# A change to a kernel

A Trainium2 kernel in Tile. Each change is traced through the code before it is run; then its result is given, and at the end why.

## The inputs

From the reference program:

~~~python
D_MODEL = 1024
BATCH = 1
SEQ = 256
DEPTH = 1
N_META = 16
CHUNK = 128
Q_BLOCK = 128
PAD = CHUNK - N_META
D_SSD = 2 * D_MODEL
SSD_HEAD_DIM = 64
H_SSD = D_SSD // SSD_HEAD_DIM
SSD_GROUPS = 4
D_STATE = 128
CONV_K = 4
CONV_DIM = D_SSD + 2 * SSD_GROUPS * D_STATE
H_ATT = 16
ATT_HEAD_DIM = 64
D_ATT = H_ATT * ATT_HEAD_DIM
N_COLS = D_SSD + CONV_DIM + H_SSD + D_ATT + 3 * D_ATT + H_ATT + 2 * D_MODEL
EPS = 1e-6
DEPTH_2 = 2
CONV_CH = 512
N_HEADS = 8
HEAD_DIM = 64
ATTN_CH = N_HEADS * HEAD_DIM
D_MIX = CONV_CH + ATTN_CH
D_IN = 2 * CONV_CH + 3 * ATTN_CH
CONV_K_2 = 31
GRID_W = 64
WIN_R = 8
WIN_C = 16
Q_CB = 16
N_CB = GRID_W // Q_CB
BAND_C = Q_CB + WIN_C
D_FF = 2816
N_EXPERTS = 8
TOP_K = 2
D_FF_EXPERT = 3584
MOE_BLK = 128
N_DENSE = (DEPTH_2 + 1) // 2
N_MOE = DEPTH_2 // 2
D_PLE = 256
LN_EPS = 1e-5
DEEPNORM_ALPHA = (2.0 * DEPTH_2) ** 0.25
DEEPNORM_BETA = (8.0 * DEPTH_2) ** -0.25
_drawn_inputs = setup_inputs
def setup_inputs(seed=0):
    out = dict(first_inputs(seed))
    for name, value in second_inputs(seed + 1).items():
        if name != "x":
            out[name + "_2"] = value
    return out
def setup_inputs(seed=0):
    import zlib
    import numpy as np
    out = dict(_drawn_inputs(seed))
    spreads = {}
    factors = {'b_in_2': 5.729,
     'conv_b_2': 5.953,
     'conv_ln_g_2': 7.331,
     'conv_ln_b_2': 14.11,
     'rpb_2': 64.0,
     'ple_gate_b_2': 25.535,
     'b_out_2': 3.403}
    for name, (base, spread) in spreads.items():
        noise = np.random.default_rng([zlib.crc32(name.encode()), seed]).standard_normal(out[name].shape)
        drawn = base * np.exp(spread * noise) if base else spread * noise
        out[name] = __import__('jax').numpy.asarray(drawn.astype(out[name].dtype))
    for name, factor in factors.items():
        out[name] = (out[name] * factor).astype(out[name].dtype)
    return out
~~~

## The kernel

This version passes the check below. Parts that the changes do not touch are left out, as marked.

~~~python
from contextlib import ExitStack
import numpy as np
import concourse.bass as bass
import concourse.tile as tile
from concourse import mybir
F32 = mybir.dt.float32
F32R = mybir.dt.float32r
BF16 = mybir.dt.bfloat16
I32 = mybir.dt.int32
AF = mybir.ActivationFunctionType
OP = mybir.AluOpType
AX = mybir.AxisListType
PSUM = bass.MemoryType.PSUM
P = 128
D = 1024
NT = 2
KD = 8
META = 16
TALL = META + NT * P
# ... lines 20 to 30 left out
NE = 8
FE = 3584
NJ = FE // 512
# ... lines 34 to 49 left out
def _stream1(w_in, w_ps, w_pa, w_out):
# ... lines 51 to 65 left out
    for j in range(4):
        u += _cols(w_in[:, O_G + D + 256 * j:O_G + D + 256 * (j + 1)])
# ... lines 68 to 70 left out
def _stream_mix(w, wo, pw, pg):
    u = _rows(pw, D)
# ... lines 73 to 87 left out
def _stream_moe(w1, w3, w2):
    out = np.empty((NE, 6 * NJ, P, UNIT), np.float32)
    for e in range(NE):
        for j in range(NJ):
            c = slice(512 * j, 512 * j + 512)
# ... lines 93 to 95 left out
def _consts():
    i = np.arange(P)
    ident = np.eye(P)
# ... lines 99 to 105 left out
    return np.concatenate([ident, tri, stri, caus, sgn, iota, less], 1).astype(np.float32)
_, C_TRI, C_STRI, C_CAUS, C_SGN, C_IOTA, C_LESS = 0, 128, 256, 384, 512, 513, 641
# ... lines 108 to 118 left out
def _host(i):
# ... lines 120 to 122 left out
    a["x"] = g["x"].reshape(NT, P, D)
# ... lines 124 to 138 left out
    for l in range(2):
# ... lines 140 to 142 left out
        a["cols2"].append(np.concatenate(
            [_per_part(g["b_in_2"][l])] + [_per_part(g["conv_w_2"][l][t]) for t in range(31)]
            + [_per_part(g[n][l]) for n in ("conv_b_2", "conv_ln_g_2", "conv_ln_b_2")], 1))
        a["rows2"].append(np.stack([g[n][l] for n in ("b_out_2", "ln1_g_2", "ln1_b_2", "ple_gate_b_2",
                                                     "ln2_g_2", "ln2_b_2")]))
        t = np.pad(g["rpb_2"][l], ((0, 0), (0, 0), (0, 1)), constant_values=NEG)[:, dr, dc].reshape(4, 2, NT, P, NT * P)
        a["rpb"].append(t.transpose(0, 3, 1, 2, 4).reshape(4, P, 1024))
        a["pT"].append(_kt(np.ascontiguousarray(g["p_2"][l, 0].T)))
# ... lines 151 to 153 left out
    a["wm"] = _stream_moe(g["moe_w1_2"][0], g["moe_w3_2"][0], g["moe_w2_2"][0])
    a["wr"] = np.concatenate([_flat(_kt(g["w_router_2"][0])), _per_part(g["ln2_g_2"][1]), _per_part(g["ln2_b_2"][1])], 1)
    return a
R_PRE, R_SSD, R_POST, R_AL = 0, 1024, 3072, 4096
def _steps(order):
    return [(e, order[:i].count(e)) for i, e in enumerate(order)]
def _moe_order(steps):
    out = []
    for i in range(len(steps) + 1):
        if i < len(steps):
            out += [(steps[i][0], 6 * steps[i][1] + t) for t in ((0, 2, 1, 3) if steps[i][0] in TURNS else range(4))]
        if i:
# ... lines 166 to 172 stand in the diff
FIXED = [e for e, _ in _moe_order(STEPS)].index(4)
class Unit:
    def __init__(self, raw, parts, width):
        self.raw = raw.rearrange("p (k c) -> p k c", c=width)
        self.parts = [[t.rearrange("p (k c) -> p k c", c=width) for t in p] for p in parts]
        self.n = UNIT // width
    def __call__(self, k, c=slice(None)):
        i, k = divmod(k, self.n // len(self.parts))
        return [t[:, k, c] for t in self.parts[i]]
class Kern:
    def __init__(self, tc, ctx, A, nring=(4, 3)):
# ... lines 184 to 190 left out
        self.ps = ctx.enter_context(tc.tile_pool(name="ps", bufs=1, space=PSUM))
        self.hold = ctx.enter_context(ExitStack())
        self.x1 = self.hold.enter_context(tc.tile_pool(name="hold", bufs=1, side="right")).tile([P, NT, D], F32, name="ha")
# ... lines 194 to 197 left out
        if "wm" in A:
            self.srcs += [(A["wm"][0, u], e in WIDE) for e, u in _moe_order(STEPS)[:FIXED]]
    def load_ident(self):
        self.cst = self.const.tile([P, N_CONST], F32, name="cst")
        self.nc.scalar.dma_start(self.cst[:, :P], self.A["consts"][:, :P])
        self.ident = self.cst[:, :P]
    def load_consts(self):
# ... lines 205 to 212 left out
        nc.vector.tensor_copy(self.identb, self.ident)
        self.nidentb = self.const.tile([P, P], BF16, name="nidentb")
        nc.vector.tensor_scalar(self.nidentb, self.ident, -1.0, None, op0=OP.mult)
# ... lines 216 to 219 left out
    def bank(self, shape, name):
        return self.ps.tile(shape, F32, name=name, bufs=2 if name == "tp" else 3)
    def prepare(self, src, split=True):
        nc = self.nc
        raw = self.next_of(self.raws).tile([P, UNIT], F32, name="raw")
        nc.sync.dma_start(raw, src)
        out, w = [], UNIT // HALVES
        for i in range(HALVES if split else 0):
# ... lines 228 to 231 left out
            nc.scalar.copy(hi, x)
            nc.vector.tensor_sub(lo, x, hi.bitcast(F32))
            out.append((hi, lo))
        return raw, out
    def next_of(self, pools):
        pools.append(pools.pop(0))
        return pools[-1]
    def rows_unit(self, width):
        while self.srcs and len(self.ready) <= self.ahead:
            self.ready.append(self.prepare(*self.srcs.pop(0)))
        return Unit(*self.ready.pop(0), width)
# ... lines 243 to 249 left out
    def f_out(self, out, w, c, x, t0, t1):
        n = w.n
        for k in range(n):
            if w.parts:
                self.mm3(out, *w(k, slice(c, c + P)),
# ... lines 255 to 257 left out
    def t_out(self, outs, w, k0, x, t0, kall):
        n = w.n
        for tb in range(NT):
            for k in range(n):
                kk = k0 + k
                s = slice(t0 + tb * P, t0 + (tb + 1) * P)
                self.mm3(outs[tb], x[0][:, kk, s], x[1][:, kk, s], *w(k),
                         kk == 0, kk == kall - 1)
    def t_jobs(self, jobs, x, t0=0):
        for tb in range(NT):
            s = slice(t0 + tb * P, t0 + (tb + 1) * P)
            for outs, w, ks in jobs:
                for k, kk, start, stop in ks:
                    if w.parts:
                        self.mm3(outs[tb], x[0][:, kk, s], x[1][:, kk, s], *w(k), start, stop)
                    else:
                        self.nc.tensor.matmul(outs[tb], x[2][:, kk, s], w.raw[:, k], start=start, stop=stop)
    def split(self, hi, lo, src):
        self.nc.scalar.copy(hi, src)
# ... lines 277 to 296 left out
    def row(self, pool, src, off, n, name, bufs=None, eng=None):
# ... lines 298 to 311 left out
    def first_block(self):
        tc, nc, A = self.tc, self.nc, self.A
        with ExitStack() as ctx:
            ph = ctx.enter_context(tc.tile_pool(name="b1", bufs=1))
            u = (ph.tile([P, KD, TALL], F32R, name="uhi"), ph.tile([P, KD, TALL], F32R, name="ulo"))
# ... lines 317 to 324 left out
            with tc.tile_pool(name="ssd", bufs=1, side="right") as sp:
                af = self.x1.rearrange("p a b -> p (a b)").rearrange("p (k t) -> p k t", t=NT * P)
                with tc.tile_pool(name="att", bufs=1) as ap:
                    for g in range(5):
                        new = self.b1_qkv(ap, g, u) if g < 4 else self.b1_xbc(sp, 0, u)
                        if g:
                            self.b1_att(ap, g - 1, *old, af)
                        old = new
# ... lines 333 to 338 left out
                for g in range(4):
# ... lines 340 to 343 left out
                    self.b1_ssd(sp, g, parts.pop(g), zw, y)
            self.rowp = self.hold.enter_context(tc.tile_pool(name="rows", bufs=1, side="right"))
# ... lines 346 to 348 left out
            with tc.tile_pool(name="mrg", bufs=1, side="right") as mp:
                return self.b1_merge(mp, yp, u, y, af, p1)
    def b1_gate(self, j, half, u, dst):
        w = self.cols_unit()
        for e in range(2):
            m = 8 * half + 2 * j + e
            acc = self.bank([P, NT * P], "acc")
            self.f_out(acc, w, e * P, u, META, TALL)
            self.nc.scalar.activation(dst[e], acc, AF.Tanh, scale=0.5, bias=self.hgb[:, m:m + 1])
    def b1_norm(self, u, others):
        tc, nc, A = self.tc, self.nc, self.A
        with tc.tile_pool(name="nrm", bufs=1, side="right") as pool:
            xs = []
            self.load_ident()
            xm = pool.tile([META, D], F32, name="xm")
            for tb in range(NT):
                x = pool.tile([P, D], F32, name=f"x{tb}")
                nc.sync.dma_start(x, A["x"][tb])
                xs.append((x, P, META + tb * P))
                if tb == 0:
                    g = self.row(pool, A["rows1"], R_PRE, D, "gpre", eng=nc.sync)
                    nc.sync.dma_start(xm, A["meta"])
                    xs.append((xm, META, 0))
            others()
            self.load_consts()
            for x, n, c0 in xs:
                xn = pool.tile([P, D], F32, name="xn", bufs=3)[:n]
# ... lines 376 to 384 left out
    def b1_dt(self, sc, rp, u, raw, al):
# ... lines 386 to 392 left out
        with tc.tile_pool(name="dt", bufs=1, side="right") as pool:
# ... lines 394 to 419 left out
            for c, (a, b) in enumerate(cks):
                nc.tensor.transpose(tp[:b - a, c, :], x[:, a:b], self.ident[:N, :N])
            nc.vector.tensor_copy(spt[:META, 0], tp[:META, 0])
            nc.vector.tensor_copy(spt[:, 1:], tp[:, 1:])
        adt = rp.tile([P, 3, 32], F32, name="adt")
        nc.vector.tensor_mul(adt[:META, 0], spt[:META, 0, :32], abc[:META])
        nc.vector.tensor_mul(adt[:, 1:], spt[:, 1:, :32], abc[:, None, :].to_broadcast([P, 2, 32]))
        sm = self.bank([P, 8, 32], "sm")
        mm = nc.tensor.matmul
        tri, ones, M = self.tri, self.ones, META
# ... lines 430 to 472 left out
        self.rnck = self.dram.tile([16, TALL], F32, name="rnck")
        for src, dst, n, ck in ((nckn, self.rnck, 16, cks),
                                (acs[:, 1:], self.racs, 32, ((0, P), (P, 2 * P)))):
            tp = self.bank([P, TALL], "tp")
            for c, (a, b) in enumerate(ck):
                nc.tensor.transpose(tp[:n, a:b], src[:b - a, c], self.ident[:b - a, :b - a])
            t = rp.tile([32, TALL], F32, name="rows", bufs=2)[:n, :ck[-1][1]]
            nc.vector.tensor_copy(t, tp[:n, :ck[-1][1]])
            nc.scalar.dma_start(dst, t)
    def conv_tile(self, sp, ps, m, out):
        nc, c = self.nc, self.cols1
        w = [c[:, 25 + 24 * t + m:26 + 24 * t + m] for t in range(4)]
        acc = sp.tile([P, TALL], F32, name="cacc", bufs=2)
        nc.scalar.activation(acc, ps, AF.Identity, bias=c[:, 1 + m:2 + m], scale=w[3])
        for d in (1, 2, 3):
            nc.vector.scalar_tensor_tensor(acc[:, d:], ps[:, :TALL - d], w[3 - d], acc[:, d:],
                                           op0=OP.mult, op1=OP.add)
        th = sp.tile([P, TALL], F32, name="cth", bufs=1)
        nc.scalar.activation(th, acc, AF.Tanh, scale=0.5)
        nc.vector.scalar_tensor_tensor(out, th, 1.0, acc, op0=OP.add, op1=OP.mult)
    def b1_xbc(self, sp, g, u):
        nc = self.nc
        cks = ((0, META), (META, META + P), (META + P, TALL))
        bc = sp.tile([P, 2, TALL], F32, name="bc", bufs=2)
        w = self.cols_unit()
        for j in range(2):
            acc = self.bank([P, TALL], "acc")
            self.f_out(acc, w, j * P, u, 0, TALL)
            self.conv_tile(sp, acc, 16 + 4 * j + g, bc[:, j])
        bt = sp.tile([P, 2, P], F32, name="bt", bufs=2)
        tp = self.bank([P, 4, P], "tp")
        nc.tensor.transpose(tp[:META, 0, :], bc[:, 0, :META], self.ident)
        nc.tensor.transpose(tp[:, 1, :], bc[:, 0, META:META + P], self.ident)
        nc.scalar.copy(bt[:META, 0], tp[:META, 0])
        nc.scalar.copy(bt[:, 1], tp[:, 1])
        xf = []
        for j in range(4):
            if j % 2 == 0:
                w = self.cols_unit()
            acc = self.bank([P, TALL], "acc")
            self.f_out(acc, w, (j % 2) * P, u, 0, TALL)
            x = sp.tile([P, TALL], F32, name="xf", bufs=4)
            self.conv_tile(sp, acc, 4 * g + j, x)
            xf.append(x)
        xt = sp.tile([P, 3, 512], F32, name="xt", bufs=2)
        for c, (a, b) in enumerate(cks):
            n = b - a
            tp = self.bank([P, 4, P], "tp")
            for j in range(4):
                nc.tensor.transpose(tp[:n, j, :], xf[j][:, a:b], self.ident)
            nc.scalar.copy(xt[:n, c], tp[:n].rearrange("p a b -> p (a b)"))
        return bc, bt, xt
    def b1_z(self, sp, g, u):
# ... lines 526 to 528 left out
        for k0 in (0, 4):
            w = self.rows_unit(512)
            self.t_out(zp, w, k0, u, META, KD)
        for tb in range(NT):
# ... lines 533 to 535 left out
    def b1_ssd(self, sp, g, parts, zw, y):
        nc, A, s = self.nc, self.A, self.s
        bc, bt, xt = parts
        cks = ((0, META), (META, META + P), (META + P, TALL))
        gn = self.row(sp, A["rows1"], R_SSD + 512 * g, 512, "gn", bufs=1)
        hs = slice(8 * g, 8 * g + 8)
        def hb(t, n=P):
            return t[:n, hs][:, :, None].to_broadcast([n, 8, 64])
# ... lines 544 to 547 left out
        nc.vector.tensor_mul(v8(xw[:META]), v8(xt[:META, 0]), hb(s["dd"][:, 0], META))
        st = self.bank([P, 512], "sm")
        nc.tensor.matmul(st, bt[:META, 0], xw[:META], start=True, stop=True)
        nc.scalar.copy(h[0], st)
# ... lines 552 to 557 left out
        for c in (1, 2):
# ... lines 559 to 586 left out
            for j in range(4):
                nc.tensor.transpose(tp[:, j], yt[:, j * P:(j + 1) * P], self.ident)
            tt = slice((c - 1) * P, c * P)
            self.split(y[0][:, 4 * g:4 * g + 4, tt], y[1][:, 4 * g:4 * g + 4, tt], tp)
    def b1_qkv(self, ap, g, u):
        nc = self.nc
        cks = ((0, META), (META, META + P), (META + P, TALL))
# ... lines 594 to 596 left out
        k = ap.tile([P, 2, TALL], F32, name="k", bufs=2)
        v = ap.tile([P, 2, TALL], F32, name="v", bufs=1)
        vt = ap.tile([P, 3, 256], F32, name="vt", bufs=2)
        z = ap.tile([P, 2, NT * P], F32, name="z", bufs=2)
        for dst, t0 in ((q, META), (k, 0), (v, 0)):
            w = self.cols_unit()
            for j in range(2):
                acc = self.bank([P, TALL], "acc")[:, t0:]
                self.f_out(acc, w, j * P, u, t0, TALL)
                if dst is q:
                    for e in range(2):
                        r = slice(64 * e, 64 * e + 64)
                        nc.scalar.activation(q[r, j, e], acc[r], AF.Copy, scale=-0.125)
                else:
                    nc.scalar.copy(dst[:, j], acc)
        for c, (s0, s1) in enumerate(cks):
            n = s1 - s0
            tp = self.bank([P, 2, P], "tp")
            for j in range(2):
                nc.tensor.transpose(tp[:n, j, :], v[:, j, s0:s1], self.ident)
            nc.scalar.copy(vt[:n, c], tp[:n].rearrange("p a b -> p (a b)"))
        w = self.cols_unit()
        for j in range(2):
            acc = self.bank([P, TALL], "acc")[:, META:]
            self.f_out(acc, w, j * P, u, META, TALL)
            nc.scalar.activation(z[:, j], acc, AF.Tanh, scale=0.5)
            nc.vector.scalar_tensor_tensor(z[:, j], z[:, j], 1.0, acc, op0=OP.add, op1=OP.mult)
# ... lines 624 to 656 stand in the diff
        if hd == 0:
            self.ck = ap.tile([P, 4, TALL], F32, name="ck", bufs=CKB)
            nc.scalar.dma_start(self.ck, self.all_rows(self.rnck, 4 * g, 4, 0, TALL))
        ck = self.ck[:, hd]
        out = []
        for tb in range(NT):
            n = META + (tb + 1) * P
# ... lines 664 to 670 stand in the diff
            sm = self.small.tile([P, 1], F32, name="smx", bufs=4)
            nc.scalar.activation(L, L, AF.Exp, bias=mx, scale=-1.0, accum_out=sm)
            nc.vector.reciprocal(sm, sm)
            nc.vector.tensor_scalar(L, L, sm, None, op0=OP.mult)
            out.append(L)
        return out
    def b1_merge(self, mp, yp, u, y, af, p1):
        tc, nc, A = self.tc, self.nc, self.A
        T = NT * P
        a = self.transposed()
        self.split(a[0], a[1], af)
        mhi = mp.tile([P, KD, T], F32R, name="mhi")
# ... lines 683 to 702 left out
        outs = [[self.ps.tile([P, 512], F32, name="sm" if c * tb else "acc", bufs=3) for tb in range(NT)]
                for c in range(2)]
        gp = self.row(yp, A["rows1"], R_POST, D, "ylo", eng=nc.sync)
        xr = yp.tile([P, NT, D], F32, name="p1")
        for tb in range(NT):
# ... lines 708 to 710 left out
        for some in ([(0, 0)], [(0, 4), (1, 0), (1, 4)]):
            self.t_jobs([(outs[c], self.rows_unit(512), [(k, k0 + k, k0 + k == 0, k0 + k == KD - 1) for k in range(4)])
                         for c, k0 in some], (mhi, mlo))
        for tb in range(NT):
            for c in range(2):
                cc = slice(512 * c, 512 * c + 512)
                nc.scalar.activation(scr, outs[c][tb], AF.Square, accum_out=ss[:, tb, c:c + 1])
                nc.vector.tensor_mul(self.x1[:, tb, cc], outs[c][tb], gp[:, cc])
        g, b = self.rowk(A["rows_in"], 0), self.rowk(A["rows_in"], D)
        hT = self.transposed()
        with tc.high_priority():
            for tb in range(NT):
                v = self.small.tile([P, 1], F32, name="ssv")
                nc.vector.tensor_add(v, ss[:, tb, 0:1], ss[:, tb, 1:2])
                nc.vector.tensor_scalar(v, v, 1.0 / D, EPS, op0=OP.mult, op1=OP.add)
                r = self.rstd(v)
                x1 = self.x1[:, tb]
                for c in range(2):
                    cc = slice(512 * c, 512 * c + 512)
# ... lines 730 to 733 left out
    def layer_norm(self, x, out, g, b, n=D, eps=LN_EPS):
# ... lines 735 to 747 left out
        for j in range(k):
            c = slice(512 * j, 512 * j + 512)
            nc.vector.scalar_tensor_tensor(out[:, c], x[:, c], mv[:, 0:1], g[:, c], op0=OP.subtract, op1=OP.mult)
            nc.vector.scalar_tensor_tensor(out[:, c], out[:, c], r, b[:, c], op0=OP.mult, op1=OP.add)
    def to_f(self, h, tb, hT):
        for q in range(2):
            tp = self.bank([P, 4, P], "tp")
            for k in range(4):
                self.nc.tensor.transpose(tp[:, k], h[:, (4 * q + k) * P:(4 * q + k + 1) * P], self.ident)
            hi, lo, whole = (t[:, 4 * q:4 * q + 4, tb * P:tb * P + P] for t in hT)
            self.nc.scalar.copy(whole, tp)
            self.split(hi, lo, tp)
    def rowk(self, src, off, name="row"):
        return self.row(self.rowp, src, off, D, "row", bufs=2)
    def second_block(self, hT, out):
        tc, nc = self.tc, self.nc
        keep = self.ctx.enter_context(tc.tile_pool(name="keep2", bufs=1))
        h, other = self.x1, keep.tile([P, NT, D], F32, name="hb")
# ... lines 766 to 777 left out
        for tb in range(NT):
            nc.sync.dma_start(out[tb], other[:, tb])
    def ple_load(self, l):
        T = NT * P
# ... lines 782 to 785 left out
    def ple_prod(self, l):
        phi, plo = self.p
        self.pw = self.hp.tile([P, NT, D], F32, name="pw")
        w = self.rows_unit(D)
        for tb in range(NT):
            for c in range(2):
                acc = self.bank([P, 512], "acc")
                for kk in range(2):
                    s = slice(tb * P, tb * P + P)
                    cc = slice(512 * c, 512 * c + 512)
                    self.mm3(acc, phi[:, kk, s], plo[:, kk, s], *w(kk, cc), kk == 0, kk == 1)
                self.nc.scalar.copy(self.pw[:, tb, 512 * c:512 * c + 512], acc)
        if l == 0:
            self.ple_load(1)
        else:
            self.pb = [self.row(self.hp, self.A["rows2"], (6 * l + 3) * D + 512 * c, 512, n)
                       for c, n in enumerate(("pT", "phi"))]
    def transposed(self):
        return tuple(self.hp.tile([P, KD, NT * P], F32 if n == "hh" else F32R, name=n) for n in ("hhi", "hlo", "hh"))
    def mix(self, l, h, hT, h1):
        tc, nc, A = self.tc, self.nc, self.A
        T = NT * P
        self.ple_prod(l)
        with ExitStack() as ctx:
            mp = ctx.enter_context(tc.tile_pool(name="mix", bufs=1, side="right"))
            cl = mp.tile([P, 156], F32, name="cols2")
            nc.scalar.dma_start(cl, A["cols2"][l])
            rows = [self.rowk(A["rows2"], (6 * l + j) * D) for j in range(3)]
# ... lines 814 to 839 left out
            def logits(hd):
                Ls.append(self.nb_logits(mp, hd, q, k, A["rpb"][l]))
            for j in range(2):
                for dst, c0 in ((q, 8), (k, 12)):
                    w = self.cols_unit()
                    for e in range(2):
# ... lines 846 to 848 left out
                        if dst is q:
                            for d in range(2):
                                h64 = slice(64 * d, 64 * d + 64)
# ... lines 852 to 860 left out
            for k0 in (0, 4):
                w = self.rows_unit(512)
                self.t_out(vp, w, k0, hT, 0, KD)
            for tb in range(NT):
                nc.scalar.copy(v[:, tb], vp[tb])
            cat = (mp.tile([P, KD, T], F32R, name="cathi"), mp.tile([P, KD, T], F32R, name="catlo"))
            for hd in range(8):
                if hd + 2 < 8:
                    logits(hd + 2)
                self.nb_out(mp, hd, Ls.pop(0), v, cl, cat)
# ... lines 871 to 881 left out
            for tb in range(NT):
                nc.vector.scalar_tensor_tensor(r[:, tb], h[:, tb], ALPHA, rows[0], op0=OP.mult, op1=OP.add)
            cn = mp.tile([P, NT, 512], F32, name="q")
            for tb in range(NT):
                tp = self.bank([P, 4, P], "sm")
                for m in range(4):
                    nc.tensor.transpose(tp[:, m], cv[:, m, tb * P:tb * P + P], self.ident)
                self.layer_norm(tp.rearrange("p a b -> p (a b)"), cn[:, tb], None, None, n=512)
            for m in range(4):
                tp = self.bank([P, T], "sm")
                for tb in range(NT):
                    nc.tensor.transpose(tp[:, tb * P:tb * P + P], cn[:, tb, m * P:m * P + P], self.ident)
# ... lines 894 to 901 left out
            outs = [[self.ps.tile([P, 512], F32, name="sm" if c * tb else "acc", bufs=3) for tb in range(NT)]
                    for c in range(2)]
            for k0 in (4, 0):
                self.t_jobs([(outs[c], self.rows_unit(512), [(k, k0 + k, k0 + k == 4, k0 + k == 3) for k in range(4)])
                             for c in range(2)], cat)
            nT = self.transposed()
            with tc.high_priority():
                for tb in range(NT):
                    for c in range(2):
                        cc = slice(512 * c, 512 * c + 512)
                        nc.vector.tensor_add(r[:, tb, cc], r[:, tb, cc], outs[c][tb])
                    self.layer_norm(r[:, tb], h1[:, tb], rows[1], rows[2])
                    self.to_f(h1[:, tb], tb, nT)
            return nT
    def nb_logits(self, mp, hd, q, k, rpb):
        nc = self.nc
        T = NT * P
        m, e = divmod(hd, 2)
# ... lines 920 to 923 left out
        for tb in range(NT):
            sp = self.bank([P, T], "acc")
            nc.tensor.matmul(sp, q[:, m, e, tb * P:tb * P + P], k[:, m], start=True, stop=True)
            L = mp.tile([P, T], F32, name="L", bufs=6)
            mx = self.small.tile([P, 1], F32, name="mx", bufs=4)
            nc.vector.tensor_tensor_reduce(out=L, in0=sp, in1=self.rb[:, e, tb], scale=1.0, scalar=-3e38,
                                           op0=OP.add, op1=OP.max, accum_out=mx)
            nc.vector.tensor_scalar(mx, mx, -1.0, None, op0=OP.mult)
            sm = self.small.tile([P, 1], F32, name="smx", bufs=4)
            nc.scalar.activation(L, L, AF.Exp, bias=mx, accum_out=sm)
            nc.vector.reciprocal(sm, sm)
            nc.scalar.activation(L, L, AF.Copy, scale=sm)
            out.append(L)
        return out
    def nb_out(self, mp, hd, L, v, cl, cat):
        nc = self.nc
        T = NT * P
# ... lines 941 to 956 stand in the diff
                                           op0=OP.add, op1=OP.subtract)
    def ple(self, h, hT, r, pb, pgs):
        nc, A = self.nc, self.A
        for c in range(2):
            outs = [self.bank([P, 512], "acc") for _ in range(NT)]
            self.t_jobs([(outs, self.rows_unit(512), [(k, k0 + k, k0 + k == 0, k0 + k == KD - 1) for k in range(4)])
                         for k0 in (0, 4)], hT)
            cc = slice(512 * c, 512 * c + 512)
            for tb in range(NT):
                t = pgs[:, tb]
                nc.vector.tensor_add(t, outs[tb], pb[c])
# ... lines 968 to 971 left out
    def dense(self, l, h, hT, h2):
        tc, nc, A = self.tc, self.nc, self.A
        T = NT * P
        with ExitStack() as ctx:
            fp = ctx.enter_context(tc.tile_pool(name="ffn", bufs=1, side="right"))
            r = h
            pb = self.rowk(A["rows2"], (6 * l + 3) * D)
            self.ple(h, hT, r, [pb[:, :512], pb[:, 512:]], fp.tile([P, NT, 512], F32, name="ghi"))
            g2 = self.rowk(A["rows2"], (6 * l + 4) * D)
            b2 = self.rowk(A["rows2"], (6 * l + 5) * D)
# ... lines 982 to 996 left out
            outs = [[self.ps.tile([P, 512], F32, name="sm" if c * tb else "acc", bufs=3) for tb in range(NT)]
                    for c in range(2)]
            for i, n in ((0, 8), (8, 8), (16, 8), (24, 8), (32, 12)):
                jobs = []
                for j in range(i, i + n, 4):
                    w = self.rows_unit(512)
                    for q in range(4):
                        c, k = divmod(j + q, KF)
                        jobs.append((outs[c], w, [(q, k, k == 0, k == KF - 1)]))
                self.t_jobs(jobs, (ghi, glo))
            nT = self.transposed()
            with tc.high_priority():
                for tb in range(NT):
                    for c in range(2):
                        cc = slice(512 * c, 512 * c + 512)
                        nc.vector.tensor_add(r[:, tb, cc], r[:, tb, cc], outs[c][tb])
# ... lines 1013 to 1015 left out
    def moe(self, l, h, hT, out):
        tc, nc, A = self.tc, self.nc, self.A
        mm = nc.tensor.matmul
        with ExitStack() as ctx:
            raw2 = ctx.enter_context(tc.tile_pool(name="raw2", bufs=3))
            mp = ctx.enter_context(tc.tile_pool(name="moe", bufs=1))
            self.gat = ctx.enter_context(tc.tile_pool(name="gat", bufs=1))
            self.xgs, self.xns, self.ohs = [], [self.gat] * 2, [self.gat] * 2
# ... lines 1024 to 1027 left out
            rt = rctx2.enter_context(tc.tile_pool(name="rt", bufs=1))
            wrh, wrl = self.wr
            thi = mp.tile([P, NT, D], F32R, name="thi")
            tlo = mp.tile([P, NT, D], F32R, name="tlo")
            with tc.high_priority():
# ... lines 1033 to 1038 left out
                nc.scalar.copy(lt, lp)
                lq = self.bank([P, NT, NE], "sm")
                for tb in range(NT):
                    nc.tensor.transpose(lq[:, tb], lt[:, tb * P:tb * P + P], self.ident[:NE, :NE])
# ... lines 1043 to 1062 left out
                pos = rt.tile([P, NT, NE], F32, name="pos")
                nc.vector.scalar_tensor_tensor(pos, pp[:, :2], 1.0, sel, op0=OP.add, op1=OP.mult)
                nc.vector.tensor_scalar(pos, pos, -1.0, None, op0=OP.add)
                mx = rt.tile([P, NT], F32, name="rmx")
                gs = rt.tile([P, NT], F32, name="rsum")
                gate = rt.tile([P, NT, NE], F32, name="gate")
                nc.vector.tensor_reduce(mx, lg, axis=AX.X, op=OP.max, negate=True)
                for tb in range(NT):
                    nc.scalar.activation(gate[:, tb], lg[:, tb], AF.Exp, bias=mx[:, tb:tb + 1])
                nc.vector.tensor_mul(gate, gate, sel)
                nc.vector.tensor_reduce(gs, gate, axis=AX.X, op=OP.add)
                nc.vector.reciprocal(gs, gs)
                nc.vector.tensor_mul(gate, gate, gs[:, :, None].to_broadcast([P, NT, NE]))
# ... lines 1076 to 1078 left out
                oh = self.one_hot(pos, first)
# ... lines 1080 to 1115 left out
                some = rt.tile([P, NE + 1], F32, name="some", bufs=2)
# ... lines 1117 to 1128 left out
            for tb in range(NT):
                choose(posp[:, tb, :NE], pos[:, tb], perm, NE)
                choose(gatep[:, tb, :NE], gate[:, tb], perm, NE)
# ... lines 1132 to 1138 left out
            first = self.gather(gate, first, oh)
            rctx2.close()
            self.hctx.close()
            self.hold.close()
            raw4 = ctx.enter_context(tc.tile_pool(name="raw4", bufs=1, side="right"))
            self.raws = [raw4] + self.raws
            self.ahead = 3
            self.mp = ctx.enter_context(tc.tile_pool(name="exp", bufs=1, side="right"))
            self.xgs, self.xns, self.ohs = [], [self.gat] * 2, [self.gat] * 2
            def narrow():
                self.raws = [p for p in self.raws if p is not raw3]
            def widen():
                rctx.close()
                more = ctx.enter_context(tc.tile_pool(name="more", bufs=1, side="right"))
                self.xgs = [more] * 4
                self.xns = [more] * 3 + self.xns
                self.ohs = [more] * 4 + self.ohs
                self.ya = more
            es = [nc.sync.value_load(who[0:1, i:i + 1], min_val=0, max_val=NE - 1) for i in range(1, NE)]
            self.srcs += [(A["wm"][0, u] if e == 0 else self.wsrc(es[e - 1], u), e in WIDE)
                          for e, u in _moe_order(STEPS)[FIXED:]]
            a, b, q = P, P // 2, P // 4
# ... lines 1161 to 1167 stand in the diff
                            at = KD * i + 4 * c + k
# ... lines 1169 to 1181 stand in the diff
                    some.enter_context(tc.If(n > i))
                    e = nc.sync.value_load(who[0:1, NE + i:NE + i + 1], min_val=0, max_val=NE - 1)
                    steps = _steps((2,) * NJ)
                    self.srcs, self.ready = [(self.wsrc(e, u),) for _, u in _moe_order(steps)], []
                    self.passes(posp, gatep, steps, r, {}, [{2: [(NE + 1 + i, a)]}], done=done)
    def last_norm(self, x, sums, out, st, g, b, dst):
        nc = self.nc
        cc = [slice(512 * i, 512 * i + 512) for i in range(2)]
        xs = []
        for c in range(2):
            xs.append(next(sums))
            for tb in range(NT):
                nc.vector.bn_stats(st[:, tb, c], xs[c][tb])
        mv = self.small.tile([P, NT, 2], F32, name="mv2", bufs=1)
        for tb in range(NT):
# ... lines 1197 to 1200 left out
        for tb in range(NT):
            mu, rr = mv[:, tb, 0:1], r[:, tb:tb + 1]
            if tb == 0:
# ... lines 1204 to 1206 left out
                nc.scalar.activation(o, xs[1][tb][:, 256:], AF.Identity, scale=rr, bias=m)
                nc.vector.tensor_mul(o, o, g[:, 768:])
                nc.vector.tensor_add(o, o, b[:, 768:])
            for c in range(2):
                n = 512 - 256 * (c > tb)
                s = slice(512 * c, 512 * c + n)
                o = out[tb][:, s]
                nc.vector.scalar_tensor_tensor(o, xs[c][tb][:, :n], mu, g[:, s], op0=OP.subtract, op1=OP.mult)
                nc.vector.scalar_tensor_tensor(o, o, rr, b[:, s], op0=OP.mult, op1=OP.add)
                nc.sync.dma_start(dst[tb][:, cc[c]], out[tb][:, cc[c]])
        for tb in range(NT):
            nc.scalar.copy(x[:, tb, cc[1]], xs[1][tb])
    def wsrc(self, e, u):
        return self.A["wm"][bass.ds(e, 1), u].rearrange("a p c -> (a p) c")
    def one_hot(self, pos, group):
        oh = self.gat.tile([P, NT, 2 * P], F32R, name="oh")
        at = 0
        for e, n in sum(group.values(), []):
            for tb in range(NT):
                self.nc.vector.tensor_scalar(oh[:, tb, at:at + n], self.iota[:, :n], pos[:, tb, e:e + 1], None,
                                             op0=OP.is_equal)
            at += n
        return oh
    def gather(self, gate, group, oh):
        nc = self.nc
        mm = nc.tensor.matmul
        blocks = sum(group.values(), [])
        starts = [sum(n for _, n in blocks[:i]) for i in range(len(blocks) + 1)]
        width = starts[-1]
        gsl = self.gat.tile([P, 3], F32, name="gsl", bufs=5)
        xs = [tuple(self.turn_of(self.xgs, [P, KD, P], "xg") for _ in range(2)) if n == P else
              (self.turn_of(self.xns, [P, KD, n], "xn", F32),) for _, n in blocks]
        for k in range(0, KD, 2):
            for i, src in enumerate(self.t):
                acc = self.bank([P, 2, 2 * P], "acc")
                for q in range(2):
                    for tb in range(NT):
                        mm(acc[:, q, :width], src[:, tb, (k + q) * P:(k + q + 1) * P], oh[:, tb, :width],
                           start=tb == 0, stop=tb == 1)
                for (_, n), at, x in zip(blocks, starts, xs):
                    src, dst = acc[:, :, at:at + n], x[i if n == P else 0][:, k:k + 2]
                    if n == P or i == 0:
                        nc.scalar.copy(dst, src)
                    else:
                        nc.vector.tensor_add(dst, dst, src)
        gp = self.bank([P, 3], "sm")
        out = []
        for i, ((e, n), at, x) in enumerate(zip(blocks, starts, xs)):
            tp = self.bank([P, NT, P], "tp")
            for tb in range(NT):
                o = oh[:, tb, at:at + n].bitcast(F32)
                for a in range(0, P, n):
                    mm(tp[a:a + n, tb], o, self.ident, start=True, stop=True)
                    mm(gp[a:a + n, i:i + 1], o, gate[:, tb, e:e + 1], start=tb == 0, stop=tb == 1)
            ohT = self.turn_of(self.ohs, [P, NT, P], "ohT")
            nc.scalar.copy(ohT, tp)
            out.append((e, x, ohT, gsl[:, i:i + 1]))
        nc.vector.tensor_copy(gsl[:, :len(blocks)], gp[:, :len(blocks)])
        return {e: [out.pop(0) for _ in b] for e, b in group.items()}
    def turn_of(self, pools, shape, name, dtype=F32R):
        pool = self.next_of(pools)
        return pool.tile(shape, dtype, name=name, bufs=pools.count(pool))
    def passes(self, pos, gate, steps, r, got, groups, aside=(), events={}, done=None):
        todo, left, ys = None, None, {}
        groups = list(groups)
        for i, step in enumerate(steps + [None]):
            new = None
# ... lines 1274 to 1280 stand in the diff
                e, j = step
                out, later = self.hidden([b[1] for b in got[e]], e in TURNS)
                new = (e, j, out)
            if left:
                self.scatter(left, r)
                left = None
            if not step:
                break
# ... lines 1289 to 1295 stand in the diff
                self.down(ys[e], gs, j, here, (0,))
                later()
                self.down(ys[e], gs, j, here, (1,))
                if j == NJ - 1:
                    left = self.scaled(ys[e], got[e])
            else:
                later()
            todo = new
        done(self.last_sums(r, todo, ys, got, aside))
    def last_sums(self, r, todo, ys, got, aside):
        nc = self.nc
        e, j, gs = todo
        here = [b[0] in aside for b in got[e]]
        cc = [slice(512 * i, 512 * i + 512) for i in range(2)]
        def scatter(c, parts):
            for tb in range(NT):
                for i, (_, ohT, t) in enumerate(parts):
                    nc.tensor.matmul(outs[tb], ohT[:, tb], t, start=c == 0 and i == 0, stop=i == len(parts) - 1)
                if c == 0:
                    nc.vector.tensor_add(r[:, tb, cc[0]], r[:, tb, cc[0]], outs[tb])
        self.down(ys[e], gs, j, here, (0,))
        outs = [self.bank([P, 512], "acc") for _ in range(NT)]
        parts = self.scaled(ys[e], got[e], (0,))
        self.down(ys[e], gs, j, here, (1,), {1: lambda: scatter(0, parts)})
        yield [r[:, tb, cc[0]] for tb in range(NT)]
        outs = [self.bank([P, 512], n) for n in ("acc", "sm")]
        for tb in range(NT):
            nc.tensor.matmul(outs[tb], self.ident, r[:, tb, cc[1]], start=True, stop=False)
        with self.tc.high_priority():
            parts = self.scaled(ys[e], got[e], (1,))
            scatter(1, parts)
        yield outs
    def hidden(self, xs, turns):
        nc, mp = self.nc, self.mp
        if turns:
            hs = self.products(xs)
        else:
            accs = []
            for i in range(2):
                accs.append(self.bank([P, 512], "acc"))
                for k0 in (0, 4):
                    w = self.rows_unit(512)
                    for k in range(4):
                        self.pair(accs[i], xs[0], k0 + k, w, k, k0 == 0, k0 + 4 == KD, 4)
            hs = [accs]
        for h in hs:
# ... lines 1342 to 1345 left out
        def later():
            for x, h in zip(xs, hs):
# ... lines 1348 to 1350 left out
                for k in range(4):
                    i = nc.tensor.transpose(tp[:, k], h[0][:, k * P:k * P + P], self.ident)
                    if k == 0:
                        self.tc.keep_in_program_order(i)
                if len(h) == 2:
                    gh, gl = (mp.tile([P, 4, P], F32R, name="egs", bufs=4) for _ in range(2))
                    self.split(gh, gl, tp)
                    out.append((gh, gl))
                else:
                    out.append((self.gated(tp, x[0].shape[-1]),))
        return out, later
    def products(self, xs):
# ... lines 1363 to 1369 stand in the diff
                            self.pair(acc, x, k0 + k, w, k, k0 == 0, k0 + 4 == KD, 4)
                    continue
                n = x[0].shape[-1]
                m = P // n // 2
                for k in range(0, 4, m):
                    for i, w in enumerate(ws):
                        for q in range(m):
                            at = P // 2 * i + n * q
                            self.nc.tensor.matmul(h[0][at:at + n], x[0][:, k0 + k + q], w.raw[:, k + q],
                                                  start=k0 + k == 0, stop=k0 + k + m == KD)
        return hs
    def gated(self, tp, n):
# ... lines 1382 to 1394 left out
    def pair(self, out, x, kx, w, k, first, last, n):
        if len(x) == 2:
            self.mm3(out, x[0][:, kx], x[1][:, kx], *w(k), first and k == 0, last and k == n - 1)
        else:
            s = x[0].shape[-1]
            m = P // s
            h = s * (k % m)
            self.nc.tensor.matmul(out[h:h + s], x[0][:, kx], w.raw[:, k], start=first and k < m,
                                  stop=last and k >= n - m)
    def down(self, ys, gs, j, aside, halves=(0, 1), between={}):
        nc = self.nc
        outs = [[self.ps.tile([P, 512], F32, name=n, bufs=3) for n in ("sm", "acc")] if a else y
# ... lines 1407 to 1413 stand in the diff
                        between[k]()
            for y, o, a in zip(ys, outs, aside):
                if not a:
                    continue
                if j == 0:
                    nc.scalar.copy(y[c], o[c])
                else:
                    nc.vector.tensor_add(y[c], y[c], o[c])
    def scaled(self, ys, blocks, halves=(0, 1)):
        nc, mp = self.nc, self.mp
        out = []
        for c in halves:
            for y, (_, _, ohT, gate) in zip(ys, blocks):
                yh = mp.tile([P, 512], F32R, name="yh", bufs=2)
                yl = mp.tile([P, 512], F32R, name="yl", bufs=2)
                nc.scalar.activation(yh, y[c], AF.Copy, scale=gate)
                nc.vector.scalar_tensor_tensor(yl, y[c], gate, yh.bitcast(F32), op0=OP.mult, op1=OP.subtract)
                out += [(c, ohT, yh), (c, ohT, yl)]
        return out
    def scatter(self, parts, r):
        nc = self.nc
        for c in range(2):
            some = [p for p in parts if p[0] == c]
            for tb in range(NT):
                acc = self.bank([P, 512], "acc")
                for i, (_, ohT, t) in enumerate(some):
                    nc.tensor.matmul(acc, ohT[:, tb], t, start=i == 0, stop=i == len(some) - 1)
                cc = slice(512 * c, 512 * c + 512)
# ... lines 1442 to 1446 left out
def kernel(**inputs):
# ... lines 1448 to 1453 left out
    out = nc.dram_tensor("out_0", (NT, P, D), F32, kind="ExternalOutput").ap()
# ... lines 1455 to 1457 left out
    return np.asarray(r.results[0]["out_0"]).reshape(1, NT * P, D)
~~~

## The check

Each version is built for the chip and then run in the instruction-level simulator with its race detector on. The run must end, and the outputs must be finite and agree with the reference within bounds. A version can fail by a data race, a semaphore race, a deadlock, NaN or inf, wrong values, a read of memory that it has not written, or a refusal by the build. The simulator fills memory that was never written with NaN and refuses most reads of bytes that still belong to an earlier tile. Tile gives a tile its slot at its first write; tiles of one tag take their slots in the order in which the code first writes them, while other ready work may be reordered; a deadlock over slots is found when the kernel is built. The race detector takes semaphore waits and drains, with what follows from them, as order. Queue order serves between TensorE's matmuls and transposes, except in the row-tile case below; on another engine it does not order a compute instruction's write after an earlier compute instruction's read, whatever the distance. It also counts as data races, when nothing orders them, two engines on one PSUM bank and 32-partition quadrant, reads included; two matmuls from different row tiles of one tiling mode into one bank and quadrant; and two Pool instructions in which different Q7 cores both read or both write the same 16 partitions, the cores being counted from each operand's start partition. A wait on an engine's compute instruction covers its earlier compute instructions. Most reads of SBUF or PSUM bytes last written under another tensor's name are refused, padding included.

## Change 1, to the kernel above

~~~diff
--- before.py
+++ after.py
@@ -166,7 +166,8 @@
             out += [(steps[i - 1][0], 6 * steps[i - 1][1] + t) for t in (4, 5)]
     return out
 TURNS = (0, 1, 4, 5, 6, 7)
-STEPS = _steps((0, 0, 0, 4, 0, 4, 0, 4, 0, 4, 0, 4, 4, 4) + (1, 5, 6) * NJ + (2, 7) * NJ + (3,) * NJ)
+STEPS = _steps((0, 0, 0, 4, 0, 4, 0, 4, 2, 0, 2, 4, 2, 0) + (2, 4) * 3 + (2, 5) + (1, 6, 7) * NJ + (3, 5) * (NJ - 1) + (3,))
+EARLY = (13, 17)
 WIDE = (1, 2, 3)
 MORE = 5
 WHOLE = [a + i for a in (0, 52) for i in (1, 2, 3, 4, 15, 16)]
@@ -624,33 +625,37 @@
         return q, k, vt, z
     def b1_att(self, ap, g, q, k, vt, z, a):
         nc = self.nc
-        last = None
-        for hd in range(5):
-            if hd < 4:
-                new = self.b1_logits(ap, g, hd, q, k)
-            if last:
-                m, e = divmod(hd - 1, 2)
-                r = slice(64 * e, 64 * e + 64)
-                if e == 0:
-                    o = self.bank([P, NT * P], "sm")
+        heads = [self.b1_logits(ap, g, hd, q, k) for hd in range(2)]
+        for m in range(2):
+            if m == 0:
+                heads.append(self.b1_logits(ap, g, 2, q, k))
+            o = self.bank([P, NT * P], "sm")
+            tpm = self.bank([META, 2, NT, P], "sm")
+            pm = ap.tile([META, 2, NT, P], F32, name="pm", bufs=2)
+            pts = []
+            for e in range(2):
                 tpx = self.bank([P, 3, P], "tp")
-                tpm = self.bank([META, NT, P], "sm")
-                for tb, L in enumerate(last):
-                    nc.tensor.transpose(tpm[:, tb], L[:, :META], self.ident)
+                for tb, L in enumerate(heads.pop(0)):
+                    nc.tensor.transpose(tpm[:, e, tb], L[:, :META], self.ident)
                     nc.tensor.transpose(tpx[:, tb], L[:, META:META + P], self.ident)
                     if tb:
                         nc.tensor.transpose(tpx[:, 2], L[:, META + P:], self.ident)
-                pt = ap.tile([P, 3, P], F32, name="pt", bufs=2)
-                pm = ap.tile([META, NT, P], F32, name="pm", bufs=2)
-                nc.scalar.copy(pt, tpx)
-                nc.vector.tensor_copy(pm, tpm)
-                vc = slice(128 * m + 64 * e, 128 * m + 64 * e + 64)
-                nc.tensor.matmul(o[r], vt[:META, 0, vc], pm.rearrange("p a b -> p (a b)"), start=True, stop=False)
-                nc.tensor.matmul(o[r], vt[:, 1, vc], pt[:, :2].rearrange("p a b -> p (a b)"), start=False, stop=False)
-                nc.tensor.matmul(o[r, P:], vt[:, 2, vc], pt[:, 2], start=False, stop=True)
-                if e:
-                    nc.vector.scalar_tensor_tensor(a[:, 2 * g + m], o, 0.5, z[:, m], op0=OP.mult, op1=OP.mult)
-            last = new
+                pts.append(ap.tile([P, 3, P], F32, name="pt", bufs=4))
+                nc.scalar.copy(pts[e], tpx)
+            nc.vector.tensor_copy(pm, tpm)
+            if m == 0:
+                heads.append(self.b1_logits(ap, g, 3, q, k))
+            for i in range(3):
+                for e in range(2):
+                    at = 64 * e
+                    vc = slice(128 * m + at, 128 * m + at + 64)
+                    if i == 0:
+                        nc.tensor.matmul(o[at:at + 64], vt[:META, 0, vc], pm[:, e].rearrange("p a b -> p (a b)"), start=True, stop=False)
+                    elif i == 1:
+                        nc.tensor.matmul(o[at:at + 64], vt[:, 1, vc], pts[e][:, :2].rearrange("p a b -> p (a b)"), start=False, stop=False)
+                    else:
+                        nc.tensor.matmul(o[at:at + 64, P:], vt[:, 2, vc], pts[e][:, 2], start=False, stop=True)
+            nc.vector.scalar_tensor_tensor(a[:, 2 * g + m], o, 0.5, z[:, m], op0=OP.mult, op1=OP.mult)
     def b1_logits(self, ap, g, hd, q, k):
         nc = self.nc
         m, e = divmod(hd, 2)
@@ -664,7 +669,7 @@
             sp = self.bank([P, TALL], "sm")[:, :n]
             nc.tensor.matmul(sp, q[:, m, e, tb * P:(tb + 1) * P], k[:, m, :n], start=True, stop=False)
             nc.tensor.matmul(sp[:, n - P:], self.nidentb, self.causb, start=False, stop=True)
-            L = ap.tile([P, TALL], F32, name="L", bufs=4)[:, :n]
+            L = ap.tile([P, TALL], F32, name="L", bufs=6)[:, :n]
             mx = self.small.tile([P, 1], F32, name="mx", bufs=4)
             nc.vector.tensor_tensor_reduce(out=L, in0=sp, in1=ck[:, :n], scale=1.0, scalar=3e38,
                                            op0=OP.add, op1=OP.min, accum_out=mx)
@@ -941,16 +946,20 @@
         m, e = divmod(hd, 2)
         if e == 0:
             self.o = self.bank([P, T], "sm")
-        o, r = self.o, slice(64 * e, 64 * e + 64)
+        o = self.o
         tp = self.bank([P, 2, T], "tp")
         for tb in range(NT):
             for c in range(2):
                 nc.tensor.transpose(tp[:, c, tb * P:tb * P + P], L[tb][:, c * P:c * P + P], self.ident)
-        pt = mp.tile([P, 2, T], F32, name="pt", bufs=2)
-        nc.scalar.copy(pt, tp)
-        for c in range(2):
-            nc.tensor.matmul(o[r], v[:, c, 64 * hd:64 * hd + 64], pt[:, c], start=c == 0, stop=c == 1)
+        if e == 0:
+            self.pts = []
+        self.pts.append(mp.tile([P, 2, T], F32, name="pt", bufs=3))
+        nc.scalar.copy(self.pts[e], tp)
         if e:
+            for c in range(2):
+                for i, pt in enumerate(self.pts):
+                    at = 64 * (hd - 1 + i)
+                    nc.tensor.matmul(o[64 * i:64 * i + 64], v[:, c, at:at + 64], pt[:, c], start=c == 0, stop=c == 1)
             bv = cl[:, 16 + m:17 + m]
             nc.scalar.activation(cat[0][:, 4 + m], o, AF.Identity, bias=bv)
             nc.vector.scalar_tensor_tensor(cat[1][:, 4 + m], o, bv, cat[0][:, 4 + m].bitcast(F32),
@@ -1161,7 +1170,7 @@
             fin, stats, gb = [], [], []
             def rows():
                 for i in range(2):
-                    t = self.ya.tile([P, D], F32, name=f"y{5 + i}")
+                    t = self.ya.tile([P, D], F32, name=f"y{6 + i}")
                     for c in range(2):
                         acc = self.bank([P, 4, P], "acc")
                         for k in range(4):
@@ -1169,13 +1178,13 @@
                             mm(acc[:, k], self.gb[:, at:at + 1].to_broadcast([P, P]), self.ident, start=True, stop=True)
                         nc.scalar.copy(t[:, 512 * c:512 * c + 512], acc.rearrange("p a b -> p (a b)"))
                     gb.append(t)
-                fin.extend(self.ya.tile([P, D], F32, name=n) for n in ("y7", "y8"))
+                fin.extend([self.ya.tile([P, D], F32, name="y8"), self.turn_of(self.xgs, [P, D], "xg", F32)])
                 stats.append(self.mp.tile([P, NT, 2, 6], F32, name="stats"))
             def done(sums):
                 self.last_norm(r, sums, fin, stats[0], *gb, out)
             self.passes(posp, gatep, STEPS, r, first, [
-                {4: [(4, b)]}, {1: [(1, a), (NE, b)], 5: [(5, b)]},
-                {6: [(6, q)], 7: [(7, q)]}, {2: [(2, a)]}, {3: [(3, a)]}], (NE, 4, 5, 6, 7), {2: narrow, 3: widen, len(STEPS) - NJ + 2: rows}, done)
+                {4: [(4, b)]}, {2: [(2, a)]}, {1: [(1, a), (NE, b)], 5: [(5, b)]},
+                {6: [(6, q)], 7: [(7, q)]}, {3: [(3, a)]}], (NE, 2, 4, 5, 6, 7), {2: narrow, 3: widen, len(STEPS) - NJ: rows}, done)
             n = nc.values_load(who[0:1, NE + MORE:], min_val=0, max_val=MORE)
             with ExitStack() as some:
                 for i in range(MORE):
@@ -1274,7 +1283,7 @@
             if i in events:
                 events[i]()
             for e, _ in steps[i:i + (3 if i > 5 else 1)]:
-                if e not in got:
+                if e not in got or len(steps) > NJ and i in EARLY and e == step[0]:
                     got.update(self.gather(gate, groups[0], self.one_hot(pos, groups.pop(0))))
             later = None
             if step:
@@ -1289,7 +1298,7 @@
             if todo:
                 e, j, gs = todo
                 if j == 0:
-                    ys[e] = [self.ya.tile([P, D], F32, name=f"y{7 if b[0] == 4 else b[0]}") if b[0] in aside else
+                    ys[e] = [self.ya.tile([P, D], F32, name="y%d" % {4: 7, 2: 6}.get(b[0], b[0])) if b[0] in aside else
                              [self.bank([P, 512], "sm") for _ in range(2)] for b in got[e]]
                     ys[e] = [[y[:, :512], y[:, 512:]] if b[0] in aside else y for y, b in zip(ys[e], got[e])]
                 here = [b[0] in aside for b in got[e]]
@@ -1363,7 +1372,7 @@
         hs = [[self.bank([P, 512], "acc") for _ in x] for x in xs]
         for k0 in (0, 4):
             ws = [self.rows_unit(512) for _ in range(2)]
-            for x, h in list(zip(xs, hs))[::1 if k0 == 0 else -1]:
+            for x, h in list(zip(xs, hs))[::-1 if k0 == 0 else 1]:
                 if len(x) == 2:
                     for w, acc in zip(ws, h):
                         for k in range(4):
@@ -1407,7 +1416,7 @@
                 for y, a in zip(ys, aside)]
         for c in halves:
             w = self.rows_unit(512)
-            for y, g, a in list(zip(outs, gs, aside))[::1 if c == 0 else -1]:
+            for y, g, a in list(zip(outs, gs, aside))[::-1 if c == 0 else 1]:
                 for k in range(4):
                     self.pair(y[c], g, k, w, k, a or j == 0, a or j == NJ - 1, 4)
                     if k in between:
~~~

### Trace

1. The hunks, in order.
- Hunk 1: `STEPS` gets a new order; `EARLY = (13, 17)` is new.
- Hunk 2: `b1_att` batches two heads; `tpm` [META,2,NT,P] in "sm", `pm` doubled, "pt" 2 to 4 slots, matmuls into `o` interleaved over e.
- Hunk 3: "L" 4 to 6 slots.
- Hunk 4: `nb_out` keeps two "pt" tiles (3 slots) and does both heads' matmuls at e=1.
- Hunk 5: row tiles become y6, y7; `fin` is y8 and a tile of tag "xg".
- Hunk 6: groups become {4}, {2}, {1,NE,5}, {6,7}, {3}; 2 joins aside; `rows` at len-NJ.
- Hunk 7: the gather condition gains `len(steps) > NJ and i in EARLY and e == step[0]`.
- Hunk 8: the y name map sends 4 to y7 and 2 to y6.
- Hunks 9 and 10: loop directions in `products` and `down` are reversed.

2. `STEPS` counted. Indices 0 to 13 are 0,0,0,4,0,4,0,4,2,0,2,4,2,0: seven 0s, four 4s, three 2s. `(2, 4) * 3` fills 14 to 19, so 4 reaches seven and 2 six. `(2, 5)` is 20 and 21, so 2 reaches seven and 5 one. `(1, 6, 7) * NJ` fills 22 to 42. `(3, 5) * 6` fills 43 to 54, and 55 is 3. Every expert has seven steps; the total is 56. `_steps` numbers j by counting, so each j runs 0 to 6. The order closes.

3. `b1_att`: does interleaving e=0 and e=1 in one bank lose a partial sum? `o[at:at + 64]` is partitions 0-63 or 64-127, quadrants 0-1 or 2-3. The Trainium skill's PSUM page says `first_mm` clears bank × written quadrants, and that groups in different quadrants of a bank are independent. The lhsT rows start at partition 0 for all three i, so no different row tiles arise. `tpm` is 2·2·128 fp32 = 2 KiB, one bank. This closes.

4. `b1_att` slots. Heads 0, 1, 2 hold 6 "L" tiles; head 3 needs two, after heads 0 and 1 were transposed earlier in the code. The order of "sm" is sp tiles, `tpm`, sp of head 3, `o`; each sp is freed by its own reduce, `tpm` by the `pm` copy, and `o` by the final DVE op. For m=1 the four "pt" slots cover two pairs. `pts[e]` and `pm` are written whole before being read. No cycle here.

5. `nb_out`: `at = 64 * (hd - 1 + i)` gives head hd-1 for i=0 and hd for i=1, landing at partitions 64·i as before. `o` is read only after both halves are written. Two live "pt" tiles fit in 3 slots. This closes.

6. Hunk 7: which gathers run at which i? The window is one step for i ≤ 5 and three afterwards.
- i=3: event `widen` runs first, then 4 is missing, so {4} is popped.
- i=6: window 0,4,2; 2 is missing, so {2} is popped.
- i=13: window 0,2,4; `step[0]` is 0 and matches once, so {1,NE,5} is popped.
- i=17: indices 17, 18, 19 are 4,2,4 and `step[0]` is 4. The condition is true for the first 4, popping {6,7}. For 2 it is false. For the second 4 `i in EARLY and e == step[0]` is true again, so {3} is popped as well.
- Afterwards every expert is in `got`, so no pop from an empty list follows.
Thus expert 3 is gathered at step 17, far ahead of its first use at step 43.

7. Is there room for expert 3's tiles at step 17? `(3, a)` has n = P, so it takes two "xg" tiles. `widen` sets `self.xgs = [more] * 4`, and `turn_of` uses `bufs=pools.count(pool)`, which is 4. Expert 4's block is b = 64 and 6, 7 are q = 32, all of tag "xn". Wide blocks since `widen`: expert 2 took two slots at i=6, and expert 1 two at i=13. All four are held.

8. When are any freed? Expert 2's x is read by `self.pair(accs[i], xs[0], ...)` in `hidden` at its steps, of which 18 and 20 are still to come. Expert 1's x is first read at step 22. So `nc.scalar.copy(dst, src)` of expert 3's gather must wait at least until step 20's matmuls.

9. Can step 20 go ahead of that blocked copy? The gather loop makes `acc = self.bank([P, 2, 2 * P], "acc")` for four k and two sources, eight tiles, against 3 "acc" slots. Expert 3's tiles come first in code order; three can be filled, and none is released, since both the hi and lo copies have no "xg" slot. Steps 17, 18 and 20 then need "acc" for `hidden` and `products`, and tiles of a tag are first written in code order. Their first writes stand behind expert 3's fourth "acc" tile. So the copy waits for step 20, step 20 waits for "acc", and "acc" waits for the copy. Reordering of other ready work does not break this, because the tag order is fixed.

10. The "ohT" slots, checked separately. `self.ohs = [more] * 4 + self.ohs` gives four in `more` first: 4, 2, 1, NE; then gat for 5 and 6. 7 returns to `more` and needs expert 4's `ohT`, which is used until its scatter after step 19. That blocks one of two "tp" banks; expert 3's `ohT` would block the second. So the extra gather is harmful on this path also. Whether a left-out line lengthens `ohs` is not shown; the finding in step 9 does not need it, since `xgs` is assigned outright in `widen`.

11. Remaining places. y6 is used by expert 2 up to about step 21, then by 6, whose first `down` is at step 24; y7 by 4, then 7. `rows` at 49 comes after 6 and 7 end at 41 and 42, and NE's y8 ends with expert 1 at 40. `fin[1]` is [P,1024] F32, the byte size of an "xg" tile. Reversing `products` and `down` changes only the order between separate outputs; each output still accumulates k0=0 before k0=4, with start and stop unchanged.

12. Space: "L" +2176 B, "pt" +3072 B and "pm" +2048 B in `att`, and +2048 B in `mix`. The totals cannot be formed from the printed lines, so no refusal is inferred.

13. Weighing: the reshaped attention and the y naming close. The certain fault is the second match of 4 in the window at i=17, which gathers {3} while experts 2 and 1 hold all four "xg" slots, and blocks the "acc" ring that expert 2 needs to finish. It holds on every schedule, and a deadlock over slots is found at the build. The forecast is a deadlock.

Verdict before the run: it deadlocks (chance of passing: 6 in 100).

### Result

The version deadlocked.

~~~text
DeadlockException: Deadlock detected!
Tile ohT_11899 (needed by I-11900, InstTensorCopy from kernel.py::1271) is waiting for a slot of tag 'ohT' (without tag= or offset=, a tile's tag is its name) of pool 'more' (bufs=4); all of that tag's slots are held by ohT_10415, ohT_10629, ohT_11343, ohT_11354.
Tile xg_11906 (needed by I-11913, InstTensorCopy from kernel.py::1258) is waiting for a slot of tag 'xg' (without tag= or offset=, a tile's tag is its name) of pool 'more' (bufs=4); all of that tag's slots are held by xg_10573, xg_10574, xg_11269, xg_11270.
Tile acc_11926 (needed by I-11927, InstMatmult from kernel.py::1253) is waiting for a slot of tag 'acc' (without tag= or offset=, a tile's tag is its name) of pool 'ps' (bufs=3); all of that tag's slots are held by acc_11908, acc_11914, acc_11920.
Tile raw_12052 (needed by I-12053, InstDMACopy from kernel.py::226) is waiting for a slot of tag 'raw' (without tag= or offset=, a tile's tag is its name) of pool 'raw4' (bufs=1); all of that tag's slots are held by raw_11754.
If the tiles on a line above must be live at the same time, raise bufs= for their tag or give some of them another tag.
  line 1464, in kernel: with tile.TileContext(nc) as tc:
~~~

## Trying a fix

Steps 6 to 9 found it: the second 4 in the window at i=17 pops {3}. Tile xg_11906 waits on experts 2 and 1 (xg_10573 to xg_11270), and acc_11926 on three "acc" banks. `i in EARLY` must match only the window's first entry.

~~~diff
--- before.py
+++ after.py
@@ -1283,6 +1283,6 @@
             if i in events:
                 events[i]()
-            for e, _ in steps[i:i + (3 if i > 5 else 1)]:
-                if e not in got or len(steps) > NJ and i in EARLY and e == step[0]:
+            for at, (e, _) in enumerate(steps[i:i + (3 if i > 5 else 1)]):
+                if e not in got or len(steps) > NJ and i in EARLY and at == 0:
                     got.update(self.gather(gate, groups[0], self.one_hot(pos, groups.pop(0))))
             later = None
~~~

Step 17 now pops {6, 7} alone; {3} is popped at i=41, after expert 2 has freed its two "xg" slots. Expert 7's ohT may still wait for expert 4's scatter at i=21, holding one "tp" bank, but the second bank carries steps 17 to 20 there. The risk is a fault in later steps or in left-out code that the build never reached, such as a weight-ring stall or a race; that is the smaller weight. Chance of passing: 77 in 100.

The patched version passed the check.

The run confirms that one pop at i=17 closes the fault, and that expert 7's "ohT" wait needs no edit in the simulator; it was not run on a chip. The patch cures the fault and keeps the early gathers of both `EARLY` steps. It gives up only the unintended early gather of {3}. Calling `gather` once ahead of the loop would be another place to mend.

## Why change 1 failed

A group gathered ahead of use may claim slots only if their release does not need banks that its own copies withhold. This rests on the check's rule that tiles of one tag are first written in code order. Before the change the loop asked only `e not in got`, and `got.update` makes that false for a repeated expert, so a window could not pop a second group for it.

On a chip. The build stops while the instructions are being ordered, so no program exists and nothing reaches a chip.

The trace in hindsight. Step 6 decided it, with the second match in the window, and steps 7 to 9 made the cycle; the message bears out the slot holders and the three filled banks. The `fin` change that step 1 lists under hunk 5 stands in hunk 6.

The result settles step 10's doubt about left-out lines: "ohT" in 'more' has four slots. The wait shown there is likely expert 7's, which belongs to the intended gather of {6,7}. The patched version leaves `self.ohs` as it was and passes, so four slots suffice and that wait alone is no deadlock. That expert 3's `ohT` would block a second "tp" bank is not shown by the message. The "eight tiles" of step 9 assume two sources in `self.t`, whose assignment is left out; three stalled tiles suffice anyway.

To carry over. When a trigger meant to fire once per step sits inside a loop over a lookahead window, count its matches for each window with repeated entries. Then list which live tiles hold every slot that the extra call needs.
